# A change to a kernel

A Trainium2 kernel in Tile. Each change is traced through the code before it is run; then its result is given, and at the end why.

## The inputs

From the reference program:

~~~python
D_MODEL = 1024
BATCH = 1
SEQ = 256
DEPTH = 2
MIX_W = D_MODEL // 4
N_BRANCH = 4
CHUNK = 64
EPS = 1e-6
ROPE_BASE = 10000.0
CONV_K = 4
RET_HEADS = 4
RET_DK = MIX_W // RET_HEADS
RET_DV = MIX_W // RET_HEADS
SSD_HEADS = 4
SSD_P = MIX_W // SSD_HEADS
SSD_N = 128
SSD_GROUPS = 2
SSD_CONV_CH = MIX_W + 2 * SSD_GROUPS * SSD_N
GLA_HEADS = 4
GLA_DK = MIX_W // (2 * GLA_HEADS)
GLA_DV = MIX_W // GLA_HEADS
GLA_RANK = 16
GLA_TAU = 16.0
ML_HEADS = 4
ML_DK = MIX_W // ML_HEADS
ML_DV = MIX_W // ML_HEADS
D_FF = 2816
N_EXPERTS = 8
TOP_K = 2
EXPERT_FF = 2816
IN_SIZES = (
    MIX_W, MIX_W, MIX_W, MIX_W,
    MIX_W, SSD_CONV_CH, SSD_HEADS,
    GLA_HEADS * GLA_DK, GLA_HEADS * GLA_DK, MIX_W, MIX_W, GLA_RANK,
    2 * MIX_W, MIX_W, MIX_W, ML_HEADS, ML_HEADS,
    N_BRANCH * D_MODEL,
)
IN_COLS = sum(IN_SIZES)
MIX_WIDTH = D_MODEL
ATTN_WIDTH = MIX_WIDTH // 2
POOL_WIDTH = MIX_WIDTH - ATTN_WIDTH
HEAD_DIM = 64
N_HEADS = ATTN_WIDTH // HEAD_DIM
N_KV_HEADS = 2
def setup_inputs(seed=0):
    out = dict(first_inputs(seed))
    for name, value in second_inputs(seed + 1).items():
        if name != "x":
            out[name + "_2"] = value
    return out
def setup_inputs(seed=0):
    import zlib
    import numpy as np
    out = dict(_drawn_inputs(seed))
    spreads = {}
    factors = {'ret_norm_g': 7.205,
     'ssd_conv_b': 3.326,
     'ssd_norm_g': 4.197,
     'gla_b_alpha': 3.688,
     'gla_norm_g': 4.197,
     'ml_conv_b': 4.495,
     'ml_b_i': 64.0,
     'ml_norm_g': 8.0,
     'ffn_norm_g': 2.792,
     'b_in_2': 4.612,
     'g_pre_mix_2': 3.868,
     'g_post_mix_2': 4.072,
     'g_pre_ffn_2': 3.47,
     'g_post_ffn_2': 4.366}
    for name, (base, spread) in spreads.items():
        noise = np.random.default_rng([zlib.crc32(name.encode()), seed]).standard_normal(out[name].shape)
        drawn = base * np.exp(spread * noise) if base else spread * noise
        out[name] = jnp.asarray(drawn.astype(out[name].dtype))
    for name, factor in factors.items():
        out[name] = (out[name] * factor).astype(out[name].dtype)
    return out
~~~

## The kernel

This version passes the check below. Parts that the changes do not touch are left out, as marked.

~~~python
import math
import numpy as np
import concourse.bass as bass
import concourse.tile as tile
from concourse import mybir
F32 = mybir.dt.float32
F32R = mybir.dt.float32r
I32 = mybir.dt.int32
U32 = mybir.dt.uint32
AF = mybir.ActivationFunctionType
ALU = mybir.AluOpType
PSUM = bass.MemoryType.PSUM
AX = mybir.AxisListType
P = 128
T = 256
D = 1024
KD = D // P
FF = 2816
NF = FF // P
NE = 8
CAP = 128
EPS = 1e-6
NEG = -1.0e30
_SIZES = [("rq", 256), ("rk", 256), ("rv", 256), ("rg", 256), ("sz", 256), ("sx", 256), ("sb", 256), ("sc", 256),
          ("sdt", 4), ("gq", 128), ("gk", 128), ("gv", 256), ("gr", 256), ("ga", 16), ("mqkq", 256), ("mqkk", 256),
          ("mv", 256), ("mo", 256), ("mi", 4), ("mf", 4), ("gate", 4096)]
_OFF = {}
# ... lines 28 to 31 left out
WIN_ORDER = ["mqkq", "mqkk", "sx", "sb", "sc", "sz", "gr", "rg", "small|gq", "gk", "gv", "mv", "rq", "rk", "rv", "mo"]
SD_ROW, SI_ROW, SF_ROW, GA_ROW = 0, 32, 64, 96
class Layout:
    def __init__(self):
        self.at, self.n = {}, 0
    def add(self, name, n):
        self.at[name] = (self.n, n)
        self.n += n
def par_layout():
    p = Layout()
    for l in range(2):
        for n, w in (("mixg", 8), ("ffng", 8), ("sconvw", 24), ("sconvb", 6), ("mconvw", 16), ("mconvb", 4), ("retg", 2),
                     ("ssdg", 2), ("glag", 2), ("mlg", 2), ("glab", 1), ("ssdd", 2), ("sbias", 1), ("alog", 1), ("walpha", 128)):
            p.add(f"{n}{l}", w)
    p.add("fing", 8)
    p.add("adab", 96)
    p.add("router", 64)
    return p
def par2_layout():
    p = Layout()
    for l in range(2):
        for n, w in (("bin", 10), ("gprem", 8), ("gpostm", 8), ("gpref", 8), ("gpostf", 8),
                     ("pscale", 4), ("sinks", 8)):
            p.add(f"{n}2{l}", w)
    return p
def cst_layout():
    c = Layout()
    for n, w in (("bones", 128), ("perm", 128), ("cos", 256), ("sin", 256), ("cmask", 128),
                 ("lmask", 448), ("hm", 4), ("sgn", 1), ("fmask", 1)):
        c.add(n, w)
    return c
def cst2_layout():
    c = Layout()
    for n, w in (("perm2", 128), ("wmask", 384), ("rc", 64), ("inv", 1), ("invs", 1), ("triu", 128), ("iota", 256),
                 ("before", 64)):
        c.add(n, w)
    return c
PAR, PAR2, CST, CST2 = par_layout(), par2_layout(), cst_layout(), cst2_layout()
LEVELS = (64, 32, 16, 8, 4, 2, 1)
def constants():
    c = np.zeros((P, CST.n), np.float32)
    def put(name, a, arr=c, lay=CST):
        o, n = lay.at[name]
        arr[:, o:o + n] = np.asarray(a, np.float64).reshape(P, n).astype(np.float32)
# ... lines 76 to 131 left out
    def cols(v):
        v = np.ascontiguousarray(v).reshape(-1, P)
        return v.T
    par, par2 = (np.zeros((P, q.n), np.float32) for q in (PAR, PAR2))
    def put(name, a, rows=slice(0, P)):
        arr, lay = (par, PAR) if name in PAR.at else (par2, PAR2)
        o, n = lay.at[name]
        arr[rows, o:o + n] = np.asarray(a).reshape(-1, n)
# ... lines 140 to 172 left out
    def kcols(w, width=256):
        return w.reshape(KD, P, -1, width).transpose(2, 1, 0, 3).reshape(-1, P, KD * width)
    def krows(w, nk=2):
        return w.reshape(-1, nk, P, D).transpose(0, 2, 1, 3).reshape(-1, P, nk * D)
    for l in range(2):
        w = i["w_in"][l]
        def c(n):
            return w[:, _OFF[n][0]:_OFF[n][0] + _OFF[n][1]]
        small = np.zeros((D, P), np.float32)
# ... lines 182 to 189 left out
        w2 = i["w_in_2"][l]
# ... lines 191 to 199 left out
    def mcols(w):
        a = w[:, :, :2560].reshape(NE, 2, 4, P, 5, 512).transpose(0, 4, 1, 3, 2, 5).reshape(NE, 10, P, 2048)
        b = w[:, :, 2560:].reshape(NE, 8, P, 256).transpose(0, 2, 1, 3).reshape(NE, 1, P, 2048)
        return np.concatenate([a, b], 1).reshape(NE * 11, P, 2048)
# ... lines 204 to 206 left out
class Prog:
    def __init__(self, tc, a, out, stop=None):
        self.tc, self.nc, self.a, self.out, self.stop = tc, tc.nc, a, out, stop
        self.n = 0
        self.set, self.loaded, self.tabled, self.holds = None, None, [], []
    def tile(self, pool, shape, tag, dt=F32, bufs=None):
        self.n += 1
        return pool.tile(list(shape), dt, tag=tag, name=f"{tag}_{self.n}", bufs=bufs)
    def w(self, shape, tag, dt=F32, bufs=2):
        return self.tile(self.work, shape, tag, dt, bufs)
    def par(self, name, j=0, n=1, rows=slice(0, P)):
        lay, t = (PAR, self.par_t) if name in PAR.at else (PAR2, self.par2_t)
        o = lay.at[name][0] + j
        return t[rows, o:o + n]
    def cst(self, name):
        o, n = CST.at[name]
        return self.cst_t[:, o:o + n]
    def cst2(self, name):
        o, n = CST2.at[name]
        return self.cst2_t[:, o:o + n]
    def after(self, later, earlier):
        self.tc.add_manual_dep(later.ins, earlier.ins.name,
                               mybir.DependencyInfo(mybir.DependencyClass.NoSync, mybir.DependencyReason.DATA),
                               reason="activation tables in order")
    SETS = {"nle": "natural_log_exp_and_others", "silu": "silu_and_others", "sig": "sigmoid_and_others"}
    def group(self, name):
        if self.set == name:
            return
        self.set = name
        p = self.nc.scalar.preload_act_table_set(self.SETS[name])
        for i in self.tabled:
            self.after(p, i)
        if self.loaded is not None and not self.tabled:
            self.after(p, self.loaded)
        self.loaded, self.tabled = p, []
    def act(self, out, in_, func, **kw):
        i = self.nc.scalar.activation(out, in_, func, **kw)
        if func not in (AF.Copy, AF.Identity, AF.Square, AF.Abs):
            self.after(i, self.loaded)
            self.tabled.append(i)
        return i
# ... lines 248 to 262 left out
    def in_order(self):
        return self.tc.manual_schedule(engines={self.nc.vector.engine, self.nc.scalar.engine})
    def stt(self, out, a, s, b, op0, op1):
        return self.nc.vector.scalar_tensor_tensor(out, a, s, b, op0, op1)
    def mul(self, out, a, b):
        return self.nc.vector.tensor_tensor(out, a, b, ALU.mult)
    def add(self, out, a, b):
        return self.nc.vector.tensor_tensor(out, a, b, ALU.add)
    def sub(self, out, a, b):
        return self.nc.vector.tensor_tensor(out, a, b, ALU.subtract)
    def split(self, hi, lo, src):
        return self.nc.scalar.copy(hi, src), self.sub(lo, src, hi.bitcast(F32))
    def mm3(self, out, lh, ll, rh, rl, start, stop):
        m = self.nc.tensor.matmul
        i = m(out, lh, rh, start=start, stop=False, skip_group_check=True)
        m(out, lh, rl, start=False, stop=False, skip_group_check=True)
        m(out, ll, rh, start=False, stop=stop, skip_group_check=True)
        return i
    def ps(self, tag):
        return self.tile(self.psum, [P, 512], tag, bufs=self.banks[tag])
    def slot(self, tag, n, dt=F32, where=None):
        base, more = self.BASE[tag], self.more.get(tag, 0)
        if where is None:
            i = self.turn.get(tag, 0)
            self.turn[tag] = (i + 1) % (base + more)
            where = "base" if i < base else "more"
        if where == "base":
            return self.tile(self.ring, [P, n], tag, dt, base)
        return self.w([P, n], tag + "x", dt, more)
    def chunk(self, src, n=2048, where=None, cuts=1, spare=None):
        raw = self.slot("raw", 2048, where=where)
        for j in range(0, n, n // cuts):
# ... lines 295 to 309 left out
    def ahead(self, cuts=1):
        self.first = [self.chunk(q, where="base", cuts=cuts) for q in self.next]
    def kmajor(self, halves, width):
        out = []
        for hi, lo in halves:
            h, l = (t.rearrange("p (k c) -> p k c", c=width) for t in (hi, lo))
            out += [(h[:, k], l[:, k]) for k in range(hi.shape[-1] // width)]
        return out
    def wmode(self, ps, ws, xh, xl, ncol=2, start=True, stop=True):
        for k, (wh, wl) in enumerate(ws):
            for c in range(ncol):
                cs = slice(c * P, (c + 1) * P)
                self.mm3(ps[:, c * T:(c + 1) * T], wh[:, cs], wl[:, cs], xh[:, k], xl[:, k],
                         start and k == 0 and c == 0, stop and k == len(ws) - 1)
    def tmode(self, ps, ws, xh, xl):
        for k, (wh, wl) in enumerate(ws):
            for b in range(2):
                ts = slice(b * P, (b + 1) * P)
                self.mm3(ps[:, b * T:(b + 1) * T], xh[:, k, ts], xl[:, k, ts], wh, wl, k == 0 and b == 0, k == len(ws) - 1)
    def small(self, shape, tag, bufs=2):
        return self.tile(self.pers, shape, tag, F32, bufs)
    def square_sums(self, n, scale=None, tag="mm", add=None):
        s = self.small([P, 512], "sqs")
        ps = self.ps(tag)
# ... lines 334 to 349 left out
    def rsqrt(self, ms, scale, eps=None):
        r = self.w([P, 512], "t2", bufs=self.TB) if ms.shape[-1] == 512 else self.small([P, T], "rstd")
        self.act(r, ms, AF.Ln, scale=scale, bias=self.eps)
        self.act(r, r, AF.Exp, scale=-0.5)
        return r
    def pair(self, dp):
        return self.x[:, 2 * dp:2 * dp + 2].rearrange("p k t -> p (k t)")
    def half(self, banks, k):
        return banks[k // 2][:, k % 2 * T:k % 2 * T + T]
    def begin(self, g, shift=None, fin=None, alias=False):
        nc = self.nc
        W = T if shift is None else T + 2
# ... lines 362 to 403 left out
            def final():
                for k in range(KD):
                    self.stt(self.x[:, k], self.x[:, k], fin(k), r1, ALU.mult, ALU.mult)
            return r, out, final
        return r, out
    def places(self, tags, W):
        if W == T:
            ps = self.ps(tags[0])
            return [ps[:, c * T:c * T + T] for c in range(2)]
        return [self.ps(t)[:, :W] for t in tags]
    def raw_step(self, out, ws, k):
        g, shift, hi, lo = self.un
        wh, wl = ws[k]
        dp, j = divmod(k, 2)
        return [self.mm3(out[c], wh[:, c * P:c * P + P], wl[:, c * P:c * P + P], hi[dp][:, j], lo[dp][:, j],
                         k == 0 and (c == 0 or shift is not None), k == KD - 1) for c in range(2)]
    def raw(self, chunk, *tags):
        out = self.places(tags, T if self.un[1] is None else T + 2)
        ws = self.kmajor(chunk, 256)
        for k in range(KD):
            self.raw_step(out, ws, k)
        return out
    def settle(self, r, urgent=None):
        g, shift = self.un[:2]
        hh = self.tile(self.pers, [P, KD, T], "hh", F32R, 1)
        hl = self.tile(self.pers, [P, KD, T], "hl", F32R, 1)
        hs = []
        def scaled(dp):
            hs.append(self.small([P, 2, T], "xg", 3))
            for j in range(2):
                k = 2 * dp + j
                self.stt(hs[dp][:, j], self.x[:, k], g(k), r, ALU.mult, ALU.mult)
# ... lines 436 to 451 left out
    def rstd_of(self, pieces, scale):
        ps = self.ps("sm")
        for n, x in enumerate(pieces):
            sq = self.small([P, 2, T], "xg", 3).rearrange("p k t -> p (k t)")
            self.act(sq[:, :T], x, AF.Square)
            self.nc.tensor.matmul(ps[:, :T], self.ones, sq[:, :T], start=n == 0, stop=n == len(pieces) - 1)
        return self.rsqrt(ps[:, :T], scale)
    def conv(self, ps, wname, bname, j0, pad, r=None):
# ... lines 460 to 474 left out
    def scores(self, h, k, q, ps):
        r, t = slice(64 * (h % 2), 64 * (h % 2) + 64), h // 2
        m = self.nc.tensor.matmul
        m(ps[:, 0:256], k[r, t, 0:128], q[r, t, :], start=True, stop=True)
        m(ps[:, 256:384], k[r, t, 128:256], q[r, t, 128:256], start=True, stop=True)
    def values(self, po, h, v, s, tile=None, vs=None):
        t, r = (h // 2, slice(64 * (h % 2), 64 * (h % 2) + 64)) if tile is None else tile
        vs = slice(64 * h, 64 * h + 64) if vs is None else vs
        m = self.nc.tensor.matmul
        m(po[r, t * T:(t + 1) * T], v[:, 0, vs], s[:, 0:256], start=t == 0, stop=False, skip_group_check=True)
        m(po[r, t * T + 128:(t + 1) * T], v[:, 1, vs], s[:, 256:384], start=False, stop=True, skip_group_check=True)
    def row(self, src, r, ps):
        self.nc.tensor.matmul(ps, self.ident[:, r:r + 1].to_broadcast([P, P]), src, start=True, stop=True)
    def seg(self, rows, r, colT, h):
        ps = self.ps("sm")
        self.row(rows, r + h, ps[:, :T])
        e = self.w([P, 384], "seg", bufs=2)
        c = self.w([P, 2, P], "segd", bufs=2)
        for b in range(2):
            self.stt(c[:, b], ps[:, b * P:(b + 1) * P], colT[:, b, r + h:r + h + 1], self.cst("cmask"), ALU.add, ALU.min)
        self.act(e.rearrange("p (b i) -> p b i", b=3)[:, 0::2], c, AF.Exp)
        self.act(e[:, 128:256], ps[:, 128:256], AF.Exp, bias=colT[:, 2, r + h:r + h + 1])
        return e
    def headnorm(self, o, g, gate, extra=None):
        nc = self.nc
        sq = self.w([P, 512], "t2", bufs=self.TB)
        self.act(sq, o, AF.Square)
        ps = self.ps("sm")
# ... lines 503 to 518 left out
    def ysplit(self, y):
        yh = self.w([P, 2, T], "yh", F32R, bufs=2)
        yl = self.w([P, 2, T], "yl", F32R, bufs=2)
        self.split(yh.rearrange("p c t -> p (c t)"), yl.rearrange("p c t -> p (c t)"), y)
        return yh, yl
    def gla(self, sm, gq, gk, l):
        nc = self.nc
        ps = self.ps("sm")
# ... lines 527 to 553 left out
        ps = self.ps("sm")
# ... lines 555 to 569 left out
            ps = self.ps("sm")
# ... lines 571 to 585 left out
            ps = self.ps("sm")
# ... lines 587 to 591 left out
    def mixers(self, l):
# ... lines 593 to 597 left out
        def chunk(n):
            if n == "gk":
                return self.chunk(self.a[f"wgk{l}"][0], 1024)
            return self.chunk(self.a[f"win{l}"][names.index(n)])
        def wps(n):
            ps = self.ps("mm")
            self.wmode(ps, self.kmajor(chunk(n), 256), hh, hl)
            return ps
        def new(tag="u", bufs=None):
            return self.w([P, 2, T], tag, bufs=bufs or self.UB)
        def flat(t):
            return t.rearrange("p c t -> p (c t)")
# ... lines 610 to 621 left out
        ps = wps("small|gq")
        sm, gq, gk = self.w([P, T], "sml", bufs=1), self.w([P, T], "gqs", bufs=1), self.w([P, T], "gks", bufs=1)
# ... lines 624 to 657 left out
        pt = self.ps("sm")
# ... lines 659 to 684 left out
        po = self.ps("sm")
# ... lines 686 to 695 left out
            ps = self.ps("sm")
            self.scores(h, mk, mq, ps)
            self.stt(s[:, h], ps[:, :384], 0.125, e, ALU.mult, ALU.mult)
        po, pd, pe = self.ps("sm"), self.ps("sm"), self.ps("sm")
# ... lines 700 to 712 left out
        pt = self.ps("sm")
# ... lines 714 to 719 left out
            ps = self.ps("sm")
# ... lines 721 to 726 left out
        po = self.ps("sm")
# ... lines 728 to 742 left out
            p2 = self.ps("sm")
# ... lines 744 to 758 left out
            ps = self.ps("sm")
# ... lines 760 to 762 left out
        po = self.ps("sm")
# ... lines 764 to 799 left out
        mh = self.tile(self.pers, [P, KD, T], "hh", F32R, 1)
        ml = self.tile(self.pers, [P, KD, T], "hl", F32R, 1)
# ... lines 802 to 813 left out
        self.tail = lambda k: self.add(self.x[:, k], self.x[:, k], self.half(pss, k))
    def ffn(self, w1, w3, w2, begun, shifted=False, filler=0):
        r, out = begun
        acc = []
        nfp = NF // 2
        def second(f, gh, gl, where=None):
            ws = self.kmajor(self.chunk(w2[f], where=where), 1024)
            if f == nfp - 1:
                self.ahead()
            for dp in range(4):
                if f == 0:
                    acc.append(self.ps("mm"))
                self.wmode(acc[dp], [(a[:, dp * 256:dp * 256 + 256], b[:, dp * 256:dp * 256 + 256]) for a, b in ws], gh, gl,
                           start=f == 0, stop=f == nfp - 1)
        before = None
        for f in range(nfp):
# ... lines 830 to 833 left out
            pp = []
            for q, w in enumerate((w1, w3)):
                if f < 2:
                    t = self.w([P, 2, T], "t2", bufs=self.TB)
# ... lines 838 to 844 left out
                    ps = self.ps("sm")
# ... lines 846 to 858 left out
            urgent = self.split(gh.rearrange("p c t -> p (c t)"), gl.rearrange("p c t -> p (c t)"), u)
            if before is not None:
                second(*before)
            before = (f, gh, gl)
            if f == 1:
                self.wait(self.act(self.cact, self.cact, AF.Silu), late=True)
            if f:
                self.modulate(filler * f // (nfp - 1) - filler * (f - 1) // (nfp - 1))
        second(*before, where="more")
        return acc
    def ffn0(self, filler):
        self.group("nle")
        begun = self.begin(lambda k: self.par("ffng0", k))
        self.group("silu")
        acc = self.ffn(self.a["ffn1"], self.a["ffn3"], self.a["ffn2"], begun, filler=filler)
        self.tail = lambda k: self.add(self.x[:, k], self.x[:, k], self.half(acc, k))
    def route(self, ps, rcol):
        nc = self.nc
        def new(n=NE, bufs=1):
            self.n += 1
            return self.w([P, 2, n], f"r{self.n}", bufs=bufs)
        m = nc.tensor.matmul
        lg, sel, gate, rank, n, tmp = (new() for _ in range(6))
        nc.vector.tensor_copy(lg.rearrange("p b e -> p (b e)"), ps[:, :2 * NE])
        gt, eq = (self.w([P, 2, NE, NE], q, bufs=1) for q in ("gt", "eq"))
        mine, other = lg[:, :, :, None].to_broadcast([P, 2, NE, NE]), lg[:, :, None, :].to_broadcast([P, 2, NE, NE])
        nc.vector.tensor_tensor(eq, other, mine, ALU.is_equal)
        self.mul(eq, eq, self.cst2("before").rearrange("p (i j) -> p i j", i=NE)[:, None].to_broadcast([P, 2, NE, NE]))
        nc.vector.tensor_tensor(gt, other, mine, ALU.is_gt)
        self.add(gt, gt, eq)
        nc.vector.tensor_reduce(n, gt, AX.X, ALU.add)
        nc.vector.tensor_scalar(sel, n, 1.5, None, ALU.is_lt)
        ps = self.ps("sm")
        m(ps[:, 0:8], self.cst2("triu"), sel[:, 0], start=True, stop=True, skip_group_check=True)
        m(ps[:, 8:16], self.cst2("triu"), sel[:, 1], start=False, stop=False, skip_group_check=True)
        m(ps[:, 8:16], self.ones, sel[:, 0], start=False, stop=True, skip_group_check=True)
        nc.vector.tensor_copy(rank.rearrange("p b e -> p (b e)"), ps[:, :16])
        def rest():
            oh = [new(), new()]
            first = [new(1), new(1)]
            nc.vector.tensor_scalar(oh[0], n, 0.5, None, ALU.is_lt)
            self.sub(oh[1], sel, oh[0])
            for j in range(2):
                self.mul(tmp, oh[j], lg)
                nc.vector.tensor_reduce(first[j], tmp, AX.X, ALU.add)
            e, r = new(1), new(1)
            self.sub(e, first[1], first[0])
            self.mul(e, e, rcol[:, :, None])
            self.act(e, e, AF.Exp)
            nc.vector.tensor_scalar(r, e, 1.0, None, ALU.add)
            nc.vector.reciprocal(r, r)
            self.mul(e, e, r)
            self.mul(gate, oh[0], r.to_broadcast([P, 2, NE]))
            self.mul(tmp, oh[1], e.to_broadcast([P, 2, NE]))
            self.add(gate, gate, tmp)
            m(ps[:, 16:24], self.ones, sel[:, 0], start=False, stop=False, skip_group_check=True)
            m(ps[:, 16:24], self.ones, sel[:, 1], start=False, stop=True, skip_group_check=True)
            cnt = self.w([P, 1], "cnt", bufs=1)
            nc.vector.tensor_reduce(cnt, ps[:, 16:24], AX.X, ALU.max)
            return cnt
        return sel, gate, rank, rest
    def gather(self, sel, gate, rank, iota, meanwhile=None):
        nc = self.nc
        m = nc.tensor.matmul
        G = self.w([P, 2, CAP], "G", F32R, 2)
        Gg = self.w([P, 2, CAP], "Gg", F32, 2)
        for b in range(2):
            i = nc.vector.tensor_scalar(G[:, b], iota, rank[:, b], sel[:, b], ALU.is_equal, ALU.mult)
        if meanwhile is not None:
            self.holds = [(6, (self.sorted, i))]
            meanwhile()
        xh = self.w([P, KD, CAP], "xgh", F32R, 2)
        xl = self.w([P, KD, CAP], "xgl", F32R, 2)
        for q in range(2):
            for src, dst, eng in ((self.hth, xh, nc.scalar.copy), (self.htl, xl, nc.vector.tensor_copy)):
                ps = self.ps("sm")
                for k in range(4):
                    for b in range(2):
                        c = (4 * q + k) * P
                        m(ps[:, k * P:(k + 1) * P], src[:, b, c:c + P], G[:, b], start=k == 0 and b == 0, stop=b == 1,
                          skip_group_check=True)
                eng(dst[:, 4 * q:4 * q + 4], ps.rearrange("p (k s) -> p k s", k=4))
        for b in range(2):
            nc.vector.tensor_scalar(Gg[:, b], iota, rank[:, b], gate[:, b], ALU.is_equal, ALU.mult)
        pt = self.ps("sm")
        for b in range(2):
            nc.tensor.transpose(pt[:, b * P:(b + 1) * P], Gg[:, b], self.ident)
        for b in range(2):
            m(pt[:, T:T + 1], G[:, b].bitcast(F32), self.rcol[:, b:b + 1], start=b == 0, stop=b == 1, skip_group_check=True)
        st = self.w([P, T + 1], "St", bufs=2)
        nc.scalar.copy(st, pt[:, :T + 1])
        return xh, xl, st
    def width(self, f):
        return 512 if f < 5 else 256
    def up(self, cx, f, w1, w3, where=None, here=None):
        xh, xl, st = cx
        width = self.width(f)
        pp = []
        for n, w in enumerate((w1, w3)):
            ps = self.ps("mm")
            for j in range(2 if f < 5 else 1):
                ws = self.kmajor(here[j] if here is not None and n == 0 else self.chunk(w(2 * f + j), where=where), width)
                for k, (a, b) in enumerate(ws):
                    kk = 4 * j + k
                    self.mm3(ps[:, :width], xh[:, kk], xl[:, kk], a, b, kk == 0, kk == KD - 1)
            pp.append(ps)
        rs = st[:, T:T + 1]
        u = self.w([P, 512], "mu", bufs=2)
        self.act(u[:, :width], pp[0][:, :width], AF.Silu, scale=rs)
        self.stt(u[:, :width], pp[1][:, :width], rs, u[:, :width], ALU.mult, ALU.mult)
        return u
    def down(self, py, f, u, w2, where=None):
        nc = self.nc
        width = self.width(f)
        nk = width // P
        pt = self.ps("sm")
        for k in range(nk):
            nc.tensor.transpose(pt[:, k * P:(k + 1) * P], u[:, k * P:(k + 1) * P], self.ident)
        gh = self.w([P, 512], "mgh", F32R, 2)
        gl = self.w([P, 512], "mgl", F32R, 2)
        self.split(gh[:, :width], gl[:, :width], pt[:, :width])
        for j in range(nk // 2):
            ws = self.kmajor(self.chunk(w2(2 * f + j), where=where), 1024)
            for k, (a, b) in enumerate(ws):
                c = slice((2 * j + k) * P, (2 * j + k + 1) * P)
                for n in range(2):
                    ns = slice(512 * n, 512 * n + 512)
                    self.mm3(py[n], gh[:, c], gl[:, c], a[:, ns], b[:, ns], f == 0 and j == 0 and k == 0,
                             f == 5 and j == nk // 2 - 1 and k == 1)
    def scatter(self, cx, py):
        y = self.w([P, D], "my", bufs=2)
        for n in range(2):
            self.nc.scalar.copy(y[:, 512 * n:512 * n + 512], py[n])
        for dp in range(4):
            ps = self.ps("mm")
            for c in range(2):
                self.nc.tensor.matmul(ps[:, c * T:(c + 1) * T], y[:, (2 * dp + c) * P:(2 * dp + c + 1) * P], cx[2][:, :T],
                                      start=True, stop=True)
            self.add(self.pair(dp), self.pair(dp), ps)
    def moe(self):
        nc = self.nc
        m = nc.tensor.matmul
        self.group("nle")
        self.hth, self.htl = (self.tile(self.pers, [P, KD, T], n, F32R, 1).rearrange("p (b k) t -> p b (k t)", b=2) for n in ("hh", "hl"))
        pl = self.ps("sm")
        s = self.small([P, 512], "sqs")
        wr = self.w([P, KD, NE], "wr", bufs=1)
        self.mul(wr, self.par("router", 0, KD * NE).rearrange("p (k e) -> p k e", k=KD),
                 self.par("ffng1", 0, KD)[:, :, None].to_broadcast([P, KD, NE]))
        for dp in range(4):
            for j in range(2):
                self.tail(2 * dp + j)
            hf = self.w([P, 2, T], "hfm", bufs=2)
            pt = self.ps("sm")
            for j in range(2):
                k = 2 * dp + j
                self.act(hf[:, j], self.x[:, k], AF.Copy, scale=self.par("ffng1", k))
                for b in range(2):
                    c = slice(b * P, b * P + P)
                    m(pl[:, b * NE:(b + 1) * NE], self.x[:, k, c], wr[:, k], start=k == 0 and b == 0, stop=k == KD - 1,
                      skip_group_check=True)
                    nc.tensor.transpose(pt[:, (2 * b + j) * P:(2 * b + j + 1) * P], hf[:, j, c], self.ident)
            sq = s if dp == 0 else self.small([P, 2, T], "xg", 3).rearrange("p k t -> p (k t)")
            self.act(sq, self.pair(dp), AF.Square)
            if dp > 0:
                nc.gpsimd.tensor_tensor(s, s, sq, ALU.add)
            self.sorted, _ = self.split(*(t[:, :, dp * 2 * P:(dp + 1) * 2 * P] for t in (self.hth, self.htl)),
                                        pt.rearrange("p (b c) -> p b c", b=2))
        ps = self.ps("sm")
        for b in range(2):
            for j in range(2):
                m(ps[:, b:b + 1], s[:, j * T + b * P:j * T + b * P + P], self.ones[:, 0:1], start=b == 0 and j == 0, stop=j == 1,
                  skip_group_check=True)
        self.rcol = self.w([P, 2], "rcol", bufs=1)
        self.act(self.rcol, ps[:, :2], AF.Ln, scale=1.0 / D, bias=self.eps)
        self.act(self.rcol, self.rcol, AF.Exp, scale=-0.5)
        sel, gate, rank, rest = self.route(pl, self.rcol)
        iota = self.cst2("iota")
        most = self.w([P, 1], "most", I32, 1)
        def meanwhile():
            nc.vector.tensor_copy(most, rest())
            self.group("silu")
        lists = self.tc.dram_tile([NE, P, 6], F32, name="lists")
        def args(e, j):
            return (t[:, :, e:e + 1] for t in (sel, gate, rank))
        def w(name, e):
            return lambda j: self.a[name][11 * e + j]
        before, cx = None, self.gather(*args(0, 0), iota[:, :CAP], meanwhile)
        for e in range(NE):
            py = None
            for f in range(6):
                u = self.up(cx, f, w("moe1", e), w("moe3", e), here=self.first if e == 0 and f == 0 else None)
                if f == 4:
                    follow = None if e == NE - 1 else self.gather(*args(e + 1, 0), iota[:, :CAP])
                if before is not None:
                    self.down(*before[:4])
                    if before[1] == 5:
                        self.scatter(before[4], before[0])
                if f == 0:
                    py = [self.ps("sm") for _ in range(2)]
                before = (py, f, u, w("moe2", e), cx)
            if e == 0:
                packed = self.w([P, NE, 6], "packed", bufs=1)
                for n, t in enumerate((sel, gate, rank)):
                    nc.vector.tensor_copy(packed[:, :, 2 * n:2 * n + 2], t.rearrange("p b e -> p e b"))
                nc.sync.dma_start(lists.rearrange("e p c -> p e c"), packed)
                self.group("silu")
                self.cossin = self.rotary_tables()
            cx = follow
        self.ahead()
        self.down(*before[:4], where="more")
        self.scatter(before[4], before[0])
        with self.tc.If(nc.values_load(most[0:1, 0:1], min_val=0, max_val=T) > CAP):
            with self.tc.For_i(0, NE, 1) as e:
                mine = self.w([P, 3, 2, 1], "mine", bufs=1)
                nc.sync.dma_start(mine.rearrange("p n b o -> p (n b o)"), lists[bass.ds(e, 1)].rearrange("e p c -> p (e c)"))
                w1, w3, w2 = (lambda j, w=w: self.a[w][bass.ds(e * 11 + j, 1)].rearrange("e p c -> p (e c)")
                              for w in ("moe1", "moe3", "moe2"))
                cx = self.gather(mine[:, 0], mine[:, 1], mine[:, 2], iota[:, CAP:2 * CAP])
                py = [self.ps("sm") for _ in range(2)]
                for f in range(6):
                    u = self.up(cx, f, w1, w3, where="more")
                    self.down(py, f, u, w2, where="more")
                self.scatter(cx, py)
        self.tail = lambda k: None
    def rotary_tables(self):
        nc = self.nc
        pi = self.w([P, T], "pos", I32, 1)
        nc.sync.dma_start(pi, self.a["pos"])
        ang = self.w([P, T], "ang", bufs=1)
        nc.vector.tensor_copy(ang, pi)
        nc.vector.tensor_scalar(ang, ang, self.cst2("inv"), None, ALU.mult)
        k, t = self.w([P, T], "angk", bufs=1), self.w([P, T], "angt", bufs=1)
        magic = 1.5 * 2.0 ** 23
        for step in (2048.0, 1.0):
            nc.vector.tensor_scalar(k, ang, 1.0 / (2.0 * math.pi * step), magic, ALU.mult, ALU.add)
            nc.vector.tensor_scalar(k, k, -magic, None, ALU.add)
            rest = 2.0 * math.pi * step
            for n in range(4):
                if n < 3:
                    part = math.ldexp(math.floor(math.ldexp(math.frexp(rest)[0], 11)), math.frexp(rest)[1] - 11)
                else:
                    part = rest
                rest -= part
                self.stt(ang, k, -part, ang, ALU.mult, ALU.add)
        cos, sin = self.tile(self.pers, [P, T], "cos2", bufs=1), self.tile(self.pers, [P, T], "sin2", bufs=1)
        lim = 3.1415925
        nc.vector.tensor_scalar(t, ang, lim, -lim, ALU.min, ALU.max)
        self.act(sin, t, AF.Sin)
        nc.vector.tensor_scalar(sin, sin, self.cst2("invs"), None, ALU.mult)
        self.act(t, ang, AF.Abs)
        nc.vector.tensor_scalar(t, t, -1.0, math.pi / 2, ALU.mult, ALU.add)
        self.act(cos, t, AF.Sin)
        return cos, sin
    def modulate(self, n, raw=None, junk=None):
        nc = self.nc
        for _ in range(n):
            l, m = divmod(self.step, 48)
            self.step += 1
            t = self.w([P, D], "ada", bufs=3) if raw is None else raw()
            nc.sync.dma_start(t, self.a[f"ada{l}"][m])
            j = self.w([P, D], "junk", mybir.dt.bfloat16, 1) if junk is None else junk()
            self.wait(nc.vector.tensor_tensor_reduce(j, t, self.cact, 1.0, self.par("adab", self.step - 1), ALU.mult, ALU.add,
                                                     self.mod[l][:, m:m + 1]), late=True)
    def post(self, acc, g, gate):
        gg = self.small([P, 8], "gg")
        self.mul(gg, g, gate)
        put = self.square_sums(4, tag="sm", add=self.nc.vector.tensor_tensor)
        for dp in range(4):
            ms = put(dp, acc[dp])
        r = self.rsqrt(ms, 1.0 / D)
        def tail(k):
            t = self.w([P, 512], "t2", bufs=self.TB)[:, :T]
            self.stt(t, self.half(acc, k), gg[:, k:k + 1], r, ALU.mult, ALU.mult)
            self.add(self.x[:, k], self.x[:, k], t)
        self.tail = tail
    def gain(self, g, scale):
        gs = self.w([P, 8], "gs", bufs=2)
        self.stt(gs, scale, 1.0, g, ALU.add, ALU.mult)
        return gs
    def attention(self, l, mod, cos, sin):
# ... lines 1140 to 1145 left out
        if l == 0:
            fin = lambda k: self.par("fing", k)
            self.mul(gs, gs, self.par("fing", 0, 8))
        shift = mod[:, 0:8]
        r, out, *final = self.begin(lambda k: gs[:, k:k + 1], shift, fin)
        win = self.a[f"win2{l}"]
        bin_ = self.par("bin" + g, 0, 10)
        qk = self.w([P, 6, T], "qk", bufs=1)
        bias = self.w([P, 10], "bias", bufs=1)
        def evac(ps, j, dst):
            self.mul(dst, ps[:, :T], r)
            self.add(bias[:, j:j + 1], ps[:, T:T + 1], bin_[:, j:j + 1])
            nc.scalar.activation(dst, dst, AF.Identity, bias=bias[:, j:j + 1])
        def rotate(c):
            n = c.stop - c.start
            ps = self.ps("sm")
            m(ps[:, :n * T], self.cst2("perm2"), qk[:, c].rearrange("p n t -> p (n t)"), start=True, stop=True)
            t = self.w([P, 512], "t2", bufs=4)
            tv, pv = (q[:, :n * T].rearrange("p (n t) -> p n t", n=n) for q in (t, ps))
            self.mul(qk[:, c], qk[:, c], cos[:, None].to_broadcast([P, n, T]))
            self.mul(tv, pv, sin[:, None].to_broadcast([P, n, T]))
            self.add(qk[:, c], qk[:, c], tv)
# ... lines 1168 to 1175 left out
        ps = self.ps("sm")
# ... lines 1177 to 1180 left out
        mx, sm = self.w([P, 8, 2], "mx", bufs=1), self.w([P, 8, 2], "smx", bufs=1)
# ... lines 1182 to 1189 left out
                ps = self.ps("sm")
# ... lines 1191 to 1203 left out
        mh, ml = (self.tile(self.pers, [P, KD, T], n, F32R, 1) for n in ("hh", "hl"))
        def values(j):
            po = self.ps("sm")
            for h in heads[4 * j:4 * j + 4]:
                pt = self.ps("sm")
                for q in range(3):
                    nc.tensor.transpose(pt[:, q * P:(q + 1) * P], pr[:, h, q * P:(q + 1) * P], self.ident)
                s = self.w([P, 384], "s2", bufs=3)
                nc.scalar.copy(s, pt[:, :384])
                kv = h // 4
                self.values(po, h, v, s, (h % 2, slice(64 * kv, 64 * kv + 64)), slice(64 * kv, 64 * kv + 64))
            c = slice(4 + 2 * j, 6 + 2 * j)
            self.split(*(t[:, c].rearrange("p k t -> p (k t)") for t in (mh, ml)), po)
        softmax(0)
        up = self.w([P, 4, T], "up", bufs=1)
        pw = self.w([P, 4, P], "pw", bufs=1)
        nc.sync.dma_start(pw.rearrange("p q d -> p (q d)"), self.a[f"poolw{l}"])
        def pool(j):
            ua, ub = self.w([P, 2, T + 16], "ua", bufs=2), self.w([P, 2, T + 16], "ub", bufs=2)
            for t in (ua, ub):
                nc.gpsimd.memset(t[:, :, :16], 0.0)
            for c, p in enumerate(self.raw(self.chunk(win[3 + j]), "mm", "mm")):
                evac(p, 6 + 2 * j + c, ua[:, c, 16:])
            nc.vector.tensor_copy(up[:, 2 * j:2 * j + 2], ua[:, :, 16:])
            src, dst = ua, ub
            for q in range(2 * j + 2):
# ... lines 1230 to 1233 left out
                if q >= 2 * j:
                    self.stt(up[:, q, 16:], dst[:, k, 32:], 1.0 / w, up[:, q, 16:], ALU.mult, ALU.subtract)
                    hd = self.w([P, 16], "hd", bufs=2)
                    self.mul(hd, dst[:, k, 16:32], self.cst2("rc")[:, 16 * q:16 * q + 16])
                    self.sub(up[:, q, :16], hd, up[:, q, :16])
                src, dst = dst, src
        def project(j):
            for q in (2 * j, 2 * j + 1):
                ps = self.ps("sm")
                m(ps[:, :T], pw[:, q], up[:, q], start=True, stop=True)
                sc = self.par("pscale" + g, q)
                self.act(mh[:, q], ps[:, :T], AF.Copy, scale=sc)
                self.stt(ml[:, q], ps[:, :T], sc, mh[:, q].bitcast(F32), ALU.mult, ALU.subtract)
        acc = []
        def out_chunk(j, where=None):
            ws = self.kmajor(self.chunk(self.a[f"wout2{l}"][j], where=where), D)
            if j == 3:
                self.ahead()
            k = slice(2 * j, 2 * j + 2)
            for dp in range(4):
                if j == 0:
                    acc.append(self.ps("mm"))
                c = slice(dp * 256, dp * 256 + 256)
                self.wmode(acc[dp], [(a[:, c], b[:, c]) for a, b in ws], mh[:, k], ml[:, k], start=j == 0, stop=j == 3)
# ... lines 1258 to 1269 left out
        out_chunk(1)
        out_chunk(2, "more")
        out_chunk(3, "more")
        self.post(acc, self.par("gpostm" + g, 0, 8), mod[:, 16:24])
    def ffn2(self, l, mod, filler):
        g = f"2{l}"
        self.group("nle")
        gs = self.gain(self.par("gpref" + g, 0, 8), mod[:, 32:40])
        begun = self.begin(lambda k: gs[:, k:k + 1], mod[:, 24:32])
        self.group("silu")
        acc = self.ffn(self.a[f"wg2{l}"], self.a[f"wu2{l}"], self.a[f"wd2{l}"], begun, True, filler)
        self.group("nle")
        self.post(acc, self.par("gpostf" + g, 0, 8), mod[:, 40:48])
    HOLD = 4
    UB, TB, GB, SB, GT, YB = 11, 4, 6, 2, 6, 2
    ADA = (12, 28, 12, 36, 8)
    BASE = {"raw": 3, "wh": 4, "wl": 4}
    def run(self):
        from contextlib import ExitStack
        tc, nc = self.tc, self.nc
        with ExitStack() as ctx:
            def pool(name, **kw):
                return ctx.enter_context(tc.tile_pool(name=name, bufs=1, **kw))
            self.pers, self.ring, self.psum = pool("pers"), pool("ring"), pool("psum", space=PSUM)
            self.banks, self.more, self.turn = {"mm": 4, "sm": 4}, {}, {}
            a = self.a
            self.x = self.tile(self.pers, [P, KD, T], "x")
            self.par_t = self.tile(self.pers, [P, PAR.n], "par")
            nc.sync.dma_start(self.pair(0), a["x"][:, :512])
            nc.sync.dma_start(self.par_t, a["par"])
            self.next = (a["win0"][0], a["win0"][1])
            self.ahead(cuts=2)
            for dp in range(1, 4):
                nc.sync.dma_start(self.pair(dp), a["x"][:, dp * 512:dp * 512 + 512])
            self.ident = self.tile(self.pers, [P, P], "ident")
            nc.sync.dma_start(self.ident, a["ident"])
            self.ones = self.tile(self.pers, [P, P], "ones")
            nc.vector.memset(self.ones, 1.0)
            self.eps = self.tile(self.pers, [P, 1], "eps")
            nc.vector.memset(self.eps, EPS)
            self.mod = [self.tile(self.pers, [P, 48], f"mod{l}") for l in range(2)]
            self.tail = lambda k: None
            self.step = 0
            phases = (
                (self.mix0, {}, ("ffn1", 0), ("ffn3", 0)),
                (self.ff0, {"raw": 3, "wh": 3, "wl": 3}, ("win1", 0), ("win1", 1)),
                (self.mix1, {}, ("moe1", 0), ("moe1", 1)),
                (self.moe1, {"raw": 3, "wh": 3, "wl": 3}, ("win20", 2), ("win20", 0)),
                (self.att0, {"raw": 2, "wh": 3, "wl": 3}, ("wg20", 0), ("wu20", 0)),
                (self.ffb0, {"raw": 3, "wh": 4, "wl": 4}, ("win21", 2), ("win21", 0)),
                (self.att1, {"raw": 2, "wh": 3, "wl": 3}, ("wg21", 0), ("wu21", 0)),
                (self.ffb1, {"raw": 3, "wh": 4, "wl": 4}),
            )
            for n, (phase, self.more, *follow) in enumerate(phases):
                self.next = [a[name][j] for name, j in follow]
                self.turn = {"raw": 2}
                if self.more:
                    self.turn.update({"wh": 4, "wl": 4})
                with tc.tile_pool(name=f"work{n}", bufs=1, reuse_waits="tile") as self.work:
                    done = phase()
                    if done is not None:
                        for dp in range(4):
                            for j in range(2):
                                self.tail(2 * dp + j)
                            nc.sync.dma_start(self.out[0][:, 2 * dp:2 * dp + 2].rearrange("p k t -> p (k t)"), self.pair(dp))
                        return
    def load(self, name, n, tag):
        t = self.w([P, n], tag, bufs=1)
        self.nc.sync.dma_start(t, self.a[name])
        return t
    def mix(self, l):
        nc = self.nc
        self.cst_t = self.load("cst", CST.n, "cst")
        self.pad = [self.w([P, 2, T + 3], f"pad{j}", bufs=1) for j in range(2)]
        for t in self.pad:
            nc.gpsimd.memset(t[:, :, 0:3], 0.0)
        self.gk_t = [self.w([P, T], f"gkt{j}", bufs=1) for j in range(2)]
        for t in self.gk_t:
            nc.gpsimd.memset(t, 0.0)
        self.ipad = self.w([P, T], "ipad", bufs=1)
        nc.gpsimd.memset(self.ipad, 0.0)
        self.ones_v = self.ones.rearrange("p (b c) -> p b c", b=2)
        self.mixers(l)
        if self.stop == f"x{l}":
            return True
    def mix0(self):
        return self.mix(0)
    def mix1(self):
        return self.mix(1)
    def ff0(self):
        self.par2_t = self.load("par2", PAR2.n, "par2")
        self.cact = self.load("cbc", D, "cact")
        self.ffn0(filler=self.ADA[1])
        if self.stop == "f0":
            return True
    def moe1(self):
        self.cst2_t = self.load("cst2", CST2.n, "cst2")
        self.moe()
        if self.stop == "f1":
            return True
    def att(self, l):
        self.cst2_t = self.load("cst2", CST2.n, "cst2")
        self.par2_t = self.load("par2", PAR2.n, "par2")
        self.attention(l, self.mod[l], *self.cossin)
    def ffb(self, l):
        self.par2_t = self.load("par2", PAR2.n, "par2")
        self.cact = self.load("cbc", D, "cact")
        self.ffn2(l, self.mod[l], self.ADA[3 + l])
        if l == 1 or self.stop == "b2l0":
            return True
    def att0(self):
        return self.att(0)
    def att1(self):
        return self.att(1)
    def ffb0(self):
        return self.ffb(0)
    def ffb1(self):
        return self.ffb(1)
_INS = [
    "x", "mix_norm_g", "w_in", "ret_norm_g", "ssd_conv_w", "ssd_conv_b", "ssd_dt_bias", "ssd_a_log", "ssd_d", "ssd_norm_g",
    "gla_w_alpha", "gla_b_alpha", "gla_norm_g", "ml_conv_w", "ml_conv_b", "ml_b_i", "ml_b_f", "ml_norm_g", "w_branch", "w_out",
    "ffn_norm_g", "ffn_w1", "ffn_w3", "ffn_w2", "router_w", "moe_w1", "moe_w3", "moe_w2", "final_norm_g", "c_2", "positions_2",
    "ada_w_2", "ada_b_2", "w_in_2", "b_in_2", "sinks_2", "pool_w_2", "pool_scale_2", "w_out_2", "w_gate_2", "w_up_2", "w_down_2",
    "g_pre_mix_2", "g_post_mix_2", "g_pre_ffn_2", "g_post_ffn_2",
]
def kernel(**inputs):
    import concourse.bacc as _bacc
    from concourse.bass_utils import run_bass_kernel_spmd as _run
    nc = _bacc.Bacc("TRN2", target_bir_lowering=False, num_devices=1)
    arrays, aps = {}, {}
    for name, a in host_arrays({n: inputs[n] for n in _INS}).items():
        arrays[f"in_{name}_dram"] = a
        aps[name] = nc.dram_tensor(f"in_{name}_dram", a.shape, mybir.dt.from_np(a.dtype), kind="ExternalInput").ap()
    out = nc.dram_tensor("out_0_dram", [P, KD, T], F32, kind="ExternalOutput").ap()
    with tile.TileContext(nc, schedule_with_timeline_sim=True) as tc:
        Prog(tc, aps, [out]).run()
    r = _run(nc, [arrays], core_ids=[0])
    y = np.asarray(r.results[0]["out_0_dram"]).reshape(P, KD, T)
    return np.ascontiguousarray(y.transpose(2, 1, 0).reshape(1, T, D))
~~~

## The check

Each version is built for the chip and then run in the instruction-level simulator with its race detector on. The run must end, and the outputs must be finite and agree with the reference within bounds. A version can fail by a data race, a semaphore race, a deadlock, NaN or inf, wrong values, a read of memory that it has not written, or a refusal by the build. The simulator fills memory that was never written with NaN and refuses most reads of bytes that still belong to an earlier tile. Tile gives a tile its slot at its first write; tiles of one tag take their slots in the order in which the code first writes them, while other ready work may be reordered; a deadlock over slots is found when the kernel is built. The race detector takes semaphore waits and drains, with what follows from them, as order. Queue order serves between TensorE's matmuls and transposes, except in the row-tile case below; on another engine it does not order a compute instruction's write after an earlier compute instruction's read, whatever the distance. It also counts as data races, when nothing orders them, two engines on one PSUM bank and 32-partition quadrant, reads included; two matmuls from different row tiles of one tiling mode into one bank and quadrant; and two Pool instructions in which different Q7 cores both read or both write the same 16 partitions, the cores being counted from each operand's start partition. A wait on an engine's compute instruction covers its earlier compute instructions. Most reads of SBUF or PSUM bytes last written under another tensor's name are refused, padding included.

## Change 1, to the kernel above

~~~diff
--- before.py
+++ after.py
@@ -1002,13 +1002,13 @@
         self.hth, self.htl = (self.tile(self.pers, [P, KD, T], n, F32R, 1).rearrange("p (b k) t -> p b (k t)", b=2) for n in ("hh", "hl"))
         pl = self.ps("sm")
         s = self.small([P, 512], "sqs")
-        wr = self.w([P, KD, NE], "wr", bufs=1)
+        wr = self.small([P, KD, NE], "wr", 1)
         self.mul(wr, self.par("router", 0, KD * NE).rearrange("p (k e) -> p k e", k=KD),
                  self.par("ffng1", 0, KD)[:, :, None].to_broadcast([P, KD, NE]))
         for dp in range(4):
             for j in range(2):
                 self.tail(2 * dp + j)
-            hf = self.w([P, 2, T], "hfm", bufs=2)
+            hf = self.small([P, 2, T], "xg", 3)
             pt = self.ps("sm")
             for j in range(2):
                 k = 2 * dp + j
@@ -1024,15 +1024,15 @@
                 nc.gpsimd.tensor_tensor(s, s, sq, ALU.add)
             self.sorted, _ = self.split(*(t[:, :, dp * 2 * P:(dp + 1) * 2 * P] for t in (self.hth, self.htl)),
                                         pt.rearrange("p (b c) -> p b c", b=2))
+        self.rcol = self.w([P, 2], "rcol", bufs=1)
+        sel, gate, rank, rest = self.route(pl, self.rcol)
         ps = self.ps("sm")
         for b in range(2):
             for j in range(2):
                 m(ps[:, b:b + 1], s[:, j * T + b * P:j * T + b * P + P], self.ones[:, 0:1], start=b == 0 and j == 0, stop=j == 1,
                   skip_group_check=True)
-        self.rcol = self.w([P, 2], "rcol", bufs=1)
         self.act(self.rcol, ps[:, :2], AF.Ln, scale=1.0 / D, bias=self.eps)
         self.act(self.rcol, self.rcol, AF.Exp, scale=-0.5)
-        sel, gate, rank, rest = self.route(pl, self.rcol)
         iota = self.cst2("iota")
         most = self.w([P, 1], "most", I32, 1)
         def meanwhile():
@@ -1043,13 +1043,27 @@
             return (t[:, :, e:e + 1] for t in (sel, gate, rank))
         def w(name, e):
             return lambda j: self.a[name][11 * e + j]
+        def beyond():
+            with self.tc.If(nc.values_load(most[0:1, 0:1], min_val=0, max_val=T) > CAP):
+                with self.tc.For_i(0, NE, 1) as e:
+                    mine = self.w([P, 3, 2, 1], "mine", bufs=1)
+                    nc.sync.dma_start(mine.rearrange("p n b o -> p (n b o)"), lists[bass.ds(e, 1)].rearrange("e p c -> p (e c)"))
+                    w1, w3, w2 = (lambda j, w=w: self.a[w][bass.ds(e * 11 + j, 1)].rearrange("e p c -> p (e c)")
+                                  for w in ("moe1", "moe3", "moe2"))
+                    cx = self.gather(mine[:, 0], mine[:, 1], mine[:, 2], iota[:, CAP:2 * CAP])
+                    py = [self.ps("sm") for _ in range(2)]
+                    for f in range(6):
+                        u = self.up(cx, f, w1, w3, where="more")
+                        self.down(py, f, u, w2, where="more")
+                    self.scatter(cx, py)
+        mid = NE // 2 - 1
         before, cx = None, self.gather(*args(0, 0), iota[:, :CAP], meanwhile)
         for e in range(NE):
             py = None
             for f in range(6):
                 u = self.up(cx, f, w("moe1", e), w("moe3", e), here=self.first if e == 0 and f == 0 else None)
                 if f == 4:
-                    follow = None if e == NE - 1 else self.gather(*args(e + 1, 0), iota[:, :CAP])
+                    follow = None if e in (mid, NE - 1) else self.gather(*args(e + 1, 0), iota[:, :CAP])
                 if before is not None:
                     self.down(*before[:4])
                     if before[1] == 5:
@@ -1064,22 +1078,16 @@
                 nc.sync.dma_start(lists.rearrange("e p c -> p e c"), packed)
                 self.group("silu")
                 self.cossin = self.rotary_tables()
+            if e == mid:
+                self.down(*before[:4])
+                self.scatter(before[4], before[0])
+                before = None
+                beyond()
+                follow = self.gather(*args(e + 1, 0), iota[:, :CAP])
             cx = follow
         self.ahead()
         self.down(*before[:4], where="more")
         self.scatter(before[4], before[0])
-        with self.tc.If(nc.values_load(most[0:1, 0:1], min_val=0, max_val=T) > CAP):
-            with self.tc.For_i(0, NE, 1) as e:
-                mine = self.w([P, 3, 2, 1], "mine", bufs=1)
-                nc.sync.dma_start(mine.rearrange("p n b o -> p (n b o)"), lists[bass.ds(e, 1)].rearrange("e p c -> p (e c)"))
-                w1, w3, w2 = (lambda j, w=w: self.a[w][bass.ds(e * 11 + j, 1)].rearrange("e p c -> p (e c)")
-                              for w in ("moe1", "moe3", "moe2"))
-                cx = self.gather(mine[:, 0], mine[:, 1], mine[:, 2], iota[:, CAP:2 * CAP])
-                py = [self.ps("sm") for _ in range(2)]
-                for f in range(6):
-                    u = self.up(cx, f, w1, w3, where="more")
-                    self.down(py, f, u, w2, where="more")
-                self.scatter(cx, py)
         self.tail = lambda k: None
     def rotary_tables(self):
         nc = self.nc
@@ -1305,6 +1313,8 @@
             nc.sync.dma_start(self.ident, a["ident"])
             self.ones = self.tile(self.pers, [P, P], "ones")
             nc.vector.memset(self.ones, 1.0)
+            self.par2_t = self.tile(self.pers, [P, PAR2.n], "par2")
+            nc.sync.dma_start(self.par2_t, a["par2"])
             self.eps = self.tile(self.pers, [P, 1], "eps")
             nc.vector.memset(self.eps, EPS)
             self.mod = [self.tile(self.pers, [P, 48], f"mod{l}") for l in range(2)]
@@ -1357,7 +1367,6 @@
     def mix1(self):
         return self.mix(1)
     def ff0(self):
-        self.par2_t = self.load("par2", PAR2.n, "par2")
         self.cact = self.load("cbc", D, "cact")
         self.ffn0(filler=self.ADA[1])
         if self.stop == "f0":
@@ -1369,10 +1378,8 @@
             return True
     def att(self, l):
         self.cst2_t = self.load("cst2", CST2.n, "cst2")
-        self.par2_t = self.load("par2", PAR2.n, "par2")
         self.attention(l, self.mod[l], *self.cossin)
     def ffb(self, l):
-        self.par2_t = self.load("par2", PAR2.n, "par2")
         self.cact = self.load("cbc", D, "cact")
         self.ffn2(l, self.mod[l], self.ADA[3 + l])
         if l == 1 or self.stop == "b2l0":
~~~

### Trace

1. Hunks in order.
 - moe: `wr` goes from the work pool to `pers` (tag "wr", 1 buffer, [P,8,8] F32). `hf` goes from work tag "hfm" (2 buffers) to `pers` tag "xg" (3 buffers), which `sq` also uses.
 - moe: `rcol` is created and `route` is called before the norm matmuls. Two "sm" banks change order.
 - moe: the overflow block becomes `beyond()`, and `mid = 3`.
 - expert loop: the gather at f == 4 is skipped for e in (3, 7).
 - expert loop: after e == 3, a flush (down, scatter), `before = None`, `beyond()`, then a gather for expert 4.
 - the block at the end is removed.
 - run: `par2` is loaded once into `pers`. The loads in ff0, att and ffb go.

2. `wr`. `small` uses F32, the dtype that `w` had by default. `self.mul(wr, ...)` on VectorE writes all 64 columns before `m(pl..., wr[:, k])` reads them. It is made once in the program, so its single buffer has no rotation. Operands and shapes stay legal.

3. "xg" slots. First writes in code order: hf0, hf1, sq1, hf2, sq2, hf3, sq3 (dp 0 uses `s` for its square). With three slots, one possible rotation is hf0→0, hf1→1, sq1→2, hf2→0, sq2→1, hf3→2, sq3→0.
 - Can a cycle form? hf2 waits for the transposes of hf0, which need only hf0 and a `pt` bank.
 - sq2 waits for the transposes of hf1.
 - hf3 waits for `nc.gpsimd.tensor_tensor(s, s, sq, ALU.add)` of dp 1, which needs `s` and sq1, both earlier.
 - sq3 waits for the transposes of hf2.
 Every wait points backwards. Both users have shape [P,2,T], so a slot is fully rewritten: the two `AF.Copy` acts cover hf's j = 0 and 1, and the Square covers all of sq. Tile supplies the cross-engine waits for slot reuse. No fault here.

4. "sm" banks (4) in the router part. The order is pl, pt0..pt3, route's `ps`, norm `ps`, then `gather`.
 - pl stays live until `tensor_copy(lg..., ps[:, :2 * NE])` in route. The pt tiles rotate through the other three banks as `split` reads them.
 - Route's `ps` stays live until `rest()`, which runs in `meanwhile`, traced before gather's "sm" tiles. Norm `ps` takes another bank.
 - Could norm's `start=True` clear route's bits? The PSUM page of the Trainium skill confines the clear to one 2 KiB bank. Two live tiles here have separate banks, so route's columns 16:24 are still clear when `rest()` issues `start=False`. They are overwritten first and then accumulated, as intended.

5. `rcol` read before its write? In route's body, `rcol` appears only inside `rest`, in `self.mul(e, e, rcol[:, :, None])`. `rest()` is called from `meanwhile`, passed to `gather` after the Ln and Exp acts have been traced. The write of `rcol` therefore precedes that read in program order, and gather's `self.rcol[:, b:b + 1]` too. The Ln and Exp fall under "nle", before `self.group("silu")`. `sel`, `rank` and `n` do not need the norm, since `lg` was raw before as well.

6. Names in `beyond()`. `e`, `cx`, `py`, `mine`, `u` and `f` are assigned inside the function, hence local. The expert loop's integer `e` and its `cx` survive. `most`, `lists`, `iota` and `self.gather` are set before the call. `lists` is written at e == 0, and `most` in `meanwhile`, both ahead of e == 3.

7. Expert loop by hand.
 - e = 0, f = 0: `before` is None, up only, py made. f = 4: gather for expert 1. Unchanged.
 - e = 3, f = 0: down of (2,5) and scatter of expert 2. f = 4: `follow = None`. f = 5: up, then down(3,4); before = (py,5,...).
 - After it: `self.down(*before[:4])` runs f = 5, whose last matmul meets `f == 5 and j == nk // 2 - 1 and k == 1` (nk = 2, j = 0). Scatter adds to x; `before = None`.
 - `follow` is then a real tuple from `gather(*args(4, 0), ...)`, so `cx` is not None.
 - e = 4, f = 0: `before` None skips down, and py is created. f = 1: down of (4,0) with start. Nothing is lost.
 - e = 7: follow None; the final down and scatter follow `self.ahead()`.
 Every expert is gathered and scattered once. The second halves are added between experts 3 and 4; only the fp32 order of addition changes.

8. Liveness around the If. At `beyond()` expert 3 has been scattered, its `py` and `cx` are finished, and expert 4's gather is not yet traced. So neither PSUM tag holds a tile that is needed later, and G, Gg, xgh, xgl, St and my have no consumer waiting beyond the block. Inside one iteration: one gather (2 + 2 `ps`, then pt), two `py`, one `pt` per down. At most 2 py plus short-lived pt tiles sit in four "sm" banks.
 - Is something read afterwards overwritten by the loop? `hth`, `htl`, `sel`, `gate`, `rank`, `rcol`, cos2 and sin2 are only read, or untouched, there. x is meant to be updated, and Tile tracks that.

9. Weight slots. The block uses `where="more"`, which skips the turn counter. `down(3,5)` still takes the turn, so the number of turn-taking chunks is as before. Its slot in the order moves ahead of up(4,0)'s chunks, and in code order the tags still rotate first in, first out. At the end, `ahead` takes base slots and the last down takes "more". The removed block took nothing later code needs: `self.tail = lambda k: None` remains. The body of `chunk` is partly left out; the visible `holds` entry refers to `self.sorted` and the first G write, which depend on no moe chunk in the printed lines.

10. Activation tables. Inside the block the only tabled act is Silu, `self.set` being "silu" since `meanwhile`. Later acts are tied to the same `self.loaded`, and the next group ties itself to the tabled list. The move introduces no new set.

11. `par2`. PAR2.n = 2 × 54 = 108 columns, 432 bytes. `self.par2_t` is written by a DMA in run before any phase, and `self.par` picks it up for PAR2 names. It is never rewritten, so one tile under one name serves att and ffb, and `pers` outlives all work pools.

12. Space. `pers` gains 448 + 256 = 704 bytes, the 432 padded to a multiple of 32. In moe, "hfm" (4096) and "wr" leave the work pool; the att, ff0 and ffb phases give back 448. The mix phases gain the 704; their total cannot be formed, with mixers partly left out. The growth is small, so this stays a residual risk.

13. Weighing. The riskiest new access is the expert pipeline broken around the dynamic block: reuse of G, "sm" and "mm" slots after the loop, and `before`/`cx` at e = 4. It is closed by the flush `self.scatter(before[4], before[0])`, `before = None`, and the gather placed after `beyond()`. The next is the "xg" sharing, closed by the backward waits of step 3. No printed line leads to a fault; the forecast is that the version passes, with the mix phases' space as the main doubt.

Verdict before the run: it passes the check (chance of passing: 86 in 100).

### Result

The version passed the check.

## Why change 1 passed

A near version deadlocked:

~~~text
DeadlockException: Deadlock detected!
Tile raw_1836_10868 (needed by I-10869, InstDMACopy from kernel.py::295) is waiting for a slot of tag 'raw' of pool 'ring' (bufs=3); all of that tag's slots are held by raw_1800_10722, raw_1805_10744, raw_1830_10845.
Tile mu_1613_9958 (needed by I-9796, BassTileConditionalBlock from kernel.py::1047) is waiting for a slot of tag 'mu' of pool 'work3' (bufs=2); only 1 of that tag's slots is held (by mu_1564_9731), but this control-flow block can't start until as many are free as its body uses.
If the tiles on a line above must be live at the same time, raise bufs= for their tag or give some of them another tag.
[cut]
~~~

From that version to this one:

~~~diff
--- before.py
+++ after.py
@@ -1057,4 +1057,5 @@
                         self.down(py, f, u, w2, where="more")
                     self.scatter(cx, py)
+        mid = NE // 2 - 1
         before, cx = None, self.gather(*args(0, 0), iota[:, :CAP], meanwhile)
         for e in range(NE):
@@ -1063,11 +1064,9 @@
                 u = self.up(cx, f, w("moe1", e), w("moe3", e), here=self.first if e == 0 and f == 0 else None)
                 if f == 4:
-                    follow = None if e == NE - 1 else self.gather(*args(e + 1, 0), iota[:, :CAP])
+                    follow = None if e in (mid, NE - 1) else self.gather(*args(e + 1, 0), iota[:, :CAP])
                 if before is not None:
                     self.down(*before[:4])
                     if before[1] == 5:
                         self.scatter(before[4], before[0])
-                        if e == 1:
-                            beyond()
                 if f == 0:
                     py = [self.ps("sm") for _ in range(2)]
@@ -1080,4 +1079,10 @@
                 self.group("silu")
                 self.cossin = self.rotary_tables()
+            if e == mid:
+                self.down(*before[:4])
+                self.scatter(before[4], before[0])
+                before = None
+                beyond()
+                follow = self.gather(*args(e + 1, 0), iota[:, :CAP])
             cx = follow
         self.ahead()
~~~

The easiest break was putting a dynamic block in the middle of the software pipeline. The near version called `beyond()` inside `if before[1] == 5` at e == 1, f == 0. There `u = self.up(...)` had just filled a "mu" tile for (1,0), and its reader, the `down` of (1,0), stands after the block, in the f == 1 trip.

The block's `up` calls use "mu" (`bufs=2`), and the message says the block "can't start until as many are free as its body uses". One slot was held by mu_1564_9731, likely that u. So the block waited for a `down` that was queued behind it. The rule comes from the message. The "raw" wait of raw_1836_10868 is likely a consequence: ring slots held by chunks whose consumers could not proceed.

Here the flush at `e == mid` removes the straddling tile: `self.down(*before[:4])` reads the last u, `self.scatter(before[4], before[0])` ends the "sm" pair `py` and the use of `cx`, and `before = None` keeps them from being used again. `follow = None if e in (mid, NE - 1)` delays expert 4's gather until after `beyond()`. So no "mu", G, Gg, xgh, xgl or St tile is live across the block.

On a chip. No chip run of this version is shown, and a pass in the simulator leaves that open.

The trace in hindsight. The forecast was right. Steps 7 and 8 decided it: the flush before `beyond()` and the gather after it. The cause was reached in part: step 8 lists "G, Gg, xgh, xgl, St and my" and the PSUM tags, but leaves out "mu", the tag the message names, and the demand that as many slots be free as the body uses is not stated.

Step 9 is false in "the first G write": `self.holds` keeps `i` from the last trip of the loop, the write at b = 1. Step 9's reading of `chunk` also rested on left-out lines.

The pass settles step 12's doubt about space in the mix phases, and that the build finds no slot deadlock around the block.

To carry over. When an If or loop block is moved into a software-pipelined loop, list each tag its body uses and check that no tile of it, written before the block and still used after it, leaves fewer slots free than the body uses.
